# A change to a kernel

A Trainium2 kernel in raw Bass. Each change is traced through the code before it is run; then its result is given, and at the end why.

## The inputs

From the reference program:

~~~python
D_MODEL = 1024
BATCH = 1
SEQ = 512
DEPTH = 2
P_DIM = 256
D_FF = 2816
ML_HEADS = 4
ML_QK_DIM = 64
ML_V_DIM = 128
ML_CHUNK = 64
SW_Q_HEADS = 8
SW_KV_HEADS = 2
SW_HEAD_DIM = 64
WINDOW = 128
REL_BUCKETS = 32
REL_MAX_DIST = 128
EPS = 1e-6
ML_QK_W = ML_HEADS * ML_QK_DIM
ML_V_W = ML_HEADS * ML_V_DIM
SW_Q_W = SW_Q_HEADS * SW_HEAD_DIM
SW_KV_W = SW_KV_HEADS * SW_HEAD_DIM
SPLITS = (ML_QK_W, ML_QK_W, ML_V_W, ML_V_W, ML_HEADS, ML_HEADS, SW_Q_W, SW_KV_W, SW_KV_W, D_MODEL, D_MODEL)
D_IN = 2 * ML_QK_W + 2 * ML_V_W + 2 * ML_HEADS + SW_Q_W + 2 * SW_KV_W + 2 * D_MODEL
CHUNK = 128
D_MIX = D_MODEL
GMLP_HEADS = 4
GMLP_HEAD_DIM = 64
GMLP_W = GMLP_HEADS * GMLP_HEAD_DIM
SSD_HEADS = 6
SSD_HEAD_DIM = 64
SSD_W = SSD_HEADS * SSD_HEAD_DIM
SSD_GROUPS = 2
SSD_STATE = 64
SSD_CONV = 4
SSD_XBC = SSD_W + 2 * SSD_GROUPS * SSD_STATE
MLA_HEADS = 6
MLA_NOPE = 64
MLA_ROPE = 32
MLA_V = 64
MLA_W = MLA_HEADS * MLA_V
MLA_Q_RANK = 384
MLA_KV_RANK = 256
ROPE_BASE = 10000.0
def setup_inputs(seed=0):
    out = dict(first_inputs(seed))
    for name, value in second_inputs(seed + 1).items():
        if name != "x":
            out[name + "_2"] = value
    return out
def setup_inputs(seed=0):
    import zlib
    import numpy as np
    out = dict(_drawn_inputs(seed))
    spreads = {}
    factors = {'b_igate': 64.0,
     'q_norm': 6.9,
     'k_norm': 5.016,
     'sinks': 8.0,
     'ple_norm': 3.348,
     'norm_mix_g_2': 3.145,
     'gmlp_v_norm_g_2': 8.0,
     'gmlp_b_s_2': 8.0,
     'ssd_conv_b_2': 3.773,
     'ssd_norm_g_2': 18.49,
     'mla_q_norm_g_2': 8.0,
     'mla_kv_norm_g_2': 8.0,
     'norm_mlp_g_2': 2.956,
     'final_norm_g_2': 7.833,
     'ssd_d_2': 8.0}
    for name, (base, spread) in spreads.items():
        noise = np.random.default_rng([zlib.crc32(name.encode()), seed]).standard_normal(out[name].shape)
        drawn = base * np.exp(spread * noise) if base else spread * noise
        out[name] = __import__('jax').numpy.asarray(drawn.astype(out[name].dtype))
    for name, factor in factors.items():
        out[name] = (out[name] * factor).astype(out[name].dtype)
    return out
~~~

## The kernel

This version passes the check below. Parts that the changes do not touch are left out, as marked.

~~~python
from contextlib import ExitStack
import concourse.bass as bass
from concourse import mybir
F32 = mybir.dt.float32
F32R = mybir.dt.float32r
BF16 = mybir.dt.bfloat16
ALU = mybir.AluOpType
ACT = mybir.ActivationFunctionType
AX = mybir.AxisListType
P = 128
S = 512
D = 1024
KT = D // P
# ... lines 14 to 18 left out
ML_H = 4
# ... lines 20 to 46 left out
S2_IN, S2_QB, S2_KVB, S2_OUT, S2_MLP = 0, 18, 21, 24, 32
T2_IN, T2_QB, T2_KVB, T2_OUT, T2_MLP = 0, 18, 24, 31, 39
ORDER2 = [0, 1, 2, 3, 7, 8, 9, 10, 11, 12, 13, 14, 15, 16, 17, 4, 5, 6]
U_DT, U_C, U_Z = 9, 10, 15
R_FFN1, R_MIX, R_FFN2, R_PLE, R_MLOUT, R_QN, R_KN, R1 = 0, 8, 16, 24, 32, 36, 37, 38
Q_MIX, Q_MLP, Q_CQ, Q_CKV, Q_SSD, Q_GV, Q_CB, Q_CW, R2 = 0, 8, 16, 19, 21, 24, 26, 31, 51
# ... lines 53 to 59 stand in the diff
class Block1:
    base_slab, slabs, base_tile, tiles = 0, B1_SLABS, 0, B1_TILES
    norms, base_norm = 4, 0
class Block2:
    base_slab, slabs = 2 * B1_SLABS, B2_SLABS
    base_tile, tiles = 2 * B1_TILES, B2_TILES
# ... lines 66 to 68 left out
def at(layer, per_layer, const, i=None, step=0):
    e = const if layer is None else layer * per_layer + const
    return e if i is None else e + i * step
def program(nc, a):
    ctx = ExitStack()
    with ctx:
        cursor = [16512]
        def place(name, shape, dt=F32, offset=None):
            size = 2 if dt == BF16 else 4
            for n in shape[1:]:
                size *= n
            if offset is None:
                offset = cursor[0]
                cursor[0] += (size + 31) // 32 * 32
            return nc.alloc_sbuf_tensor_at(name, shape, dt, offset=offset)
        def sem(name):
            return ctx.enter_context(nc.semaphore(name))
        p2 = place("p2", [P, 2 * R2 + KT])
        small = place("small", [P, 64])
        g_first = small[:, 48:48 + KT]
        d_skip_now = place("d_skip_now", [P, 3])
        dt_now = place("dt_now", [SSD_H, 2])
        b_gate_now = place("b_gate_now", [ML_H, 2])
        pick = place("pick", [P, SSD_H], F32R)
        sinks_now = place("sinks_now", [P, SW_H])
        p1 = place("p1", [P, 2 * R1])
        assert cursor[0] <= 9 * 2048, cursor[0]
        cursor[0] = 9 * 2048
        x_sb = place("x_sb", [P, KT, S])
        xh = place("xh", [P, KT, S], F32R)
        xl = place("xl", [P, KT, S], F32R)
        raw = [place(f"raw{n}", [P, SLAB]) for n in range(RAW_SLOTS)]
        wh = [place(f"wh{n}", [P, SLAB], F32R) for n in range(SPLIT_SLOTS)]
        wl = [place(f"wl{n}", [P, SLAB], F32R) for n in range(SPLIT_SLOTS)]
        tmp_all = place("tmp_all", [P, 4, S])
        tmp = [tmp_all[:, n, :] for n in range(4)]
        p_tok = tmp_all[:, 0:2, :].rearrange("p a (b c) -> p (a b) c", b=2)
        rstd = place("rstd", [P, S])
        rows_hl = place("rows_hl", [P, S], F32R, offset=cursor[0])
        acc = place("acc", [P, S])
        var = place("var", [P, S])
# ... lines 110 to 124 stand in the diff
        pth = place("pth", [P, 2, S], F32R, offset=bias_at)
        ptl = place("ptl", [P, 2, S], F32R, offset=bias_at + 4096)
        rope = place("rope", [P, S], offset=bias_at)
        region = cursor[0]
        assert region % 2048 == 0
        def at_kb(name, kb, shape, dt=F32):
            return place(name, shape, dt, offset=region + int(kb * 1024))
# ... lines 132 to 134 left out
        rows1 = at_kb("rows1", 16, [R1, 2, P])
# ... lines 136 to 140 left out
        toep = place("toep", [P, TOEP], offset=bias_at)
        proj = at_kb("proj", 0, [P, 18, S])
        hah = at_kb("hah", 0, [P, ML_H, S], F32R)
        hal = at_kb("hal", 8, [P, ML_H, S], F32R)
# ... lines 145 to 148 left out
        num_sb = at_kb("num_sb", 50, [P, ML_H, S])
# ... lines 150 to 154 left out
        ml_rows = [at_kb(f"ml_row{n}", 68 + 2 * n, [ML_H, S]) for n in range(4)]
        ml_rows += [at_kb(f"ml_row{4 + n}", 58 + 2 * n, [ML_H, S]) for n in range(5)]
# ... lines 157 to 183 left out
        sd_p = [at_kb("sd_p0", 82, [P, 1280]), place("sd_p1", [P, 1280], offset=bias_at + 2048)]
# ... lines 185 to 193 left out
        assert region + 88 * 1024 <= nc.sbuf_usable_end, (region + 88 * 1024, nc.sbuf_usable_end)
        ident = const[:, C_IDENT:C_IDENT + P]
        mask_qs = const[:, C_MQS:C_MQS + P]
        mask_sq = const[:, C_MSQ:C_MSQ + P]
        tri_st = const[:, C_TRI:C_TRI + P]
        bank = [ctx.enter_context(nc.psum_tensor(f"bank{n}", [P, S], F32)) for n in range(4)]
        mb = ctx.enter_context(nc.psum_tensor("mb", [P, 4, S], F32))
        B4, B5, B6, B7 = (mb[:, n, :] for n in range(4))
        scratch = nc.dram_tensor("toeplitz_rows", [SW_H, P, TOEP], F32, kind="Internal").ap()
# ... lines 203 to 209 stand in the diff
            lg_ready lg_read mx_ready ex_ready share_ready pn_ready pt_ready pt_copied o_ready o_done
            sig_done mixed_ready p_landed p_turned pt_split sg_done half_read ple_added kr_landed
            gv_squared gv_ss gv_inv gv_rs gv_normed gv_turned gv_copied ws_landed ws_turned ws_copied
            gm_psum gm_done conv_done conv_silu z_silu xs_turned xs_copied
            dt_pre dt_log dt_rows_done dcol_turned dcol_copied cb_ready cb_copied abc_ready abc_copied sw_ready
# ... lines 215 to 217 left out
            fin_squared fin_y fin_turned fin_copied fin_scaled stored""".split()
# ... lines 219 to 223 left out
        def tiles_out(B, L, t, i=None, step=0):
            return at(L, B.tiles, B.base_tile + t + 1 + TILE_BANKS, i, step)
        def tiles_in(B, L, t, i=None, step=0):
# ... lines 227 to 233 left out
        def _(sp):
# ... lines 235 to 250 left out
            def ffn(L, wi, wo, n, with_p=False):
# ... lines 252 to 256 left out
                for half in range(2):
# ... lines 258 to 261 left out
                    if with_p and half == 0:
                        need = sp.lower_val(at(L, 2 * FT, 2 * FT))
                        sp.dma_start(p_tok, a["p"][bass.ds(L, 1), 0].rearrange("l (t p) c -> p (l t) c", p=P))\
                          .wait_op(s.hidden_ready, need, "sem-ge").then_inc(s.p_landed, 16)
                    for q in range(8, FT // 2):
                        load(Block1, L, n0 + q, as3(2, S), rows2c(wo, L, q * 2 * P, half * S))
            with sp.Fori(0, 2) as L:
# ... lines 269 to 273 left out
                with nc.allow_non_contiguous_dma("eight columns and parameters of a few bytes"):
                    need = sp.lower_val(L + 1)
                    sp.dma_start(gate_raw[:], cols(a["w_in"], L, GATE_COL, 8)).wait_op(s.gate_split, need, "sem-ge")\
                      .then_inc(s.gate_landed, 16)
# ... lines 278 to 280 left out
                sp.dma_start(sinks_now[:], a["sinks"][bass.ds(L, 1), :].to_broadcast([P, SW_H])).then_inc(s.small_landed, 16)
# ... lines 282 to 300 left out
            with sp.Fori(0, 2) as L:
# ... lines 302 to 305 left out
                for u, tile in enumerate(ORDER2):
                    if u == 4:
# ... lines 308 to 312 left out
                        with nc.allow_non_contiguous_dma("parameters of a few bytes"):
# ... lines 314 to 316 left out
                            for half in range(2):
                                skip = a["ssd_d_2"][bass.ds(L, 1), :].rearrange("l (i two) -> l two i", two=2)[:, half, :]
                                sp.dma_start(d_skip_now[half * 64:half * 64 + 64], skip.to_broadcast([64, 3]))\
# ... lines 320 to 367 left out
        def _(gp):
# ... lines 369 to 374 left out
            gp.sem_inc(s.gate_split, 1)
            gp.wait_ge(s.setup_rel, 2 * 16)
            gp.drain()
            gp.tensor_copy(rel_wide[:], rel[:, :, None].to_broadcast([33, SW_H, TOEP_REP])).then_inc(s.consts_ready, 1)
# ... lines 379 to 388 left out
        def _(pe):
# ... lines 390 to 395 left out
            def three(out, ah, al, bh, bl, first, last, new=False):
                one = pe.matmul(out, ah, bh, start=first, stop=False)
                if new:
                    one.then_inc(s.slab_used, 1)
                pe.matmul(out, ah, bl, start=False, stop=False)
                return pe.matmul(out, al, bh, start=False, stop=last)
# ... lines 402 to 424 left out
            def sum_squares(B, L, k):
                pe.wait_ge(s.ss_ready, half_no(B, L, k, 1))
                pe.matmul(B4, ones[:], acc[:], start=True, stop=True).then_inc(s.ss_psum, 1)
            def first_units(B, L, n, t, k, sum_early=False):
                ready = xl_wait(B, L, k)
                for half in range(2):
                    if half and not sum_early:
                        sum_squares(B, L, k)
                    for u in range(4):
# ... lines 434 to 438 left out
                        for kt in range(4 * half, 4 * half + 4):
# ... lines 440 to 442 left out
                            last = three(out, h[:, c:c + P], l[:, c:c + P], xh[:, kt, :], xl[:, kt, :], kt == 0,
# ... lines 444 to 448 left out
            def picked(h):
                return pick[64:96 + SSD_H, h:h + 1].to_broadcast([32 + SSD_H, P])
            def turn(out, in_, k=P):
                if k == P:
                    return pe.transpose(out, in_, ident)
                return pe.matmul(out, in_, const[0:k, C_IDENT:C_IDENT + k], start=True, stop=True)
            x_banks = [b[:] for b in bank] + [B4, B5, B6, B7]
# ... lines 456 to 466 left out
            for l in range(2):
                turn(B4[:, l * R1:(l + 1) * R1], rows1[:, l, :], R1)
                turn(B4[:, 2 * R1 + l * R2:2 * R1 + (l + 1) * R2], rows2[:, l, :], R2)
            turn(B4[:, 2 * R1 + 2 * R2:2 * R1 + 2 * R2 + KT], rows3[:], KT).then_inc(s.setup_t, 1)
            pe.wait_ge(s.consts_ready, 2)
            pe.wait_ge(s.setup_copied, X_ORDER.index(5) + 1)
            pe.matmul(B5[:, 0:TOEP], rel_wide[:].rearrange("k h r -> k (h r)"), onehot[:], start=True, stop=True)\
              .then_inc(s.rel_psum, 1)
            pe.wait_ge(s.setup_copied, 6)
            def ffn(L, k, n, t, wh_count):
                first_units(Block1, L, n, t, k)
                with pe.Fori(1, FT // 2) as i:
                    for u in range(4):
                        unit(Block1, L, n + u, t + u, xh, xl, i, 4)
                for half in range(2):
                    n0, t0 = n + 2 * FT + half * (FT // 2), t + 2 * FT + 4 * half
                    def down(q, i=None):
                        take_slab(Block1, L, n0 + q, i, 4)
                        h, l = wh[(n0 + q) % SPLIT_SLOTS], wl[(n0 + q) % SPLIT_SLOTS]
                        if half == 0:
                            pe.wait_ge(s.hidden_ready, at(L, 2 * FT, wh_count + 2 * q + 2, i, 8))
                        for kk_ in range(2):
                            kt = 2 * q + kk_ if i is None else i * 8 + (2 * q + kk_)
                            first, end = i is None and q == 0 and kk_ == 0, q == FT // 2 - 1 and kk_ == 1
                            for d in range(4):
# ... lines 492 to 495 left out
                                last = three(out, h[:, c:c + P], l[:, c:c + P], hh[:, kt, :], hl[:, kt, :], first, end,
# ... lines 497 to 506 left out
                            pe.wait_ge(s.p_landed, at(L, 16, 16))
                            for c in range(2):
                                for m in range(NT):
                                    last = turn(mb[:, c, m * P:(m + 1) * P], p_tok[:, m, c * P:(c + 1) * P])
                            last.then_inc(s.p_turned, 1)
            def mlstm(L):
# ... lines 513 to 523 stand in the diff
                    last.then_inc(s.v_turned, 1)
# ... lines 525 to 530 stand in the diff
                for u in range(13, 15):
                    more_in(L, u)
                pe.wait_ge(s.ml_rows_done, at(L, 1, 1))
                for t in range(NT):
                    last = turn(B5[:, ML_H * t:ML_H * t + ML_H], ml_rows[5][:, t * P:(t + 1) * P], ML_H)
                last.then_inc(s.c_turned, 1)
                more_in(L, 15)
                pe.wait_ge(s.emt_done, at(L, 1, 1))
                pe.wait_ge(s.rows_split, at(L, 1, 1))
                def minus_m(pair):
# ... lines 541 to 549 left out
                    else:
                        pe.matmul(B4, sel4[:], var[0:ML_H, :], start=True, stop=True).then_inc(s.bc_ready, 1)
                def scores(pair, j):
                    if j == 0:
                        pe.wait_ge(s.w_ready, at(L, 16, 8 * pair + 8))
                    elif j == 1 and pair:
                        pe.wait_ge(s.num_sq, at(L, ML_H, 2 * pair))
# ... lines 557 to 573 left out
                for pair in range(2):
# ... lines 575 to 583 left out
                    if pair:
                        for j in range(NT):
                            for h in range(ML_H):
                                o = ML_OFF[j]
                                last = pe.matmul(B5[32 * h:32 * h + 32, j * P:S], ones[:, 0:32], ml_p[h][:, o:o + S - j * P],
# ... lines 589 to 592 left out
                pe.wait_ge(s.num_sq, at(L, ML_H, ML_H))
                for h in range(ML_H):
                    last = pe.matmul(B7[32 * h:32 * h + 32, :], ones[:, 0:32], tmp[h][:], start=True, stop=True)
                last.then_inc(s.ml_ss, 1)
            def more_in(L, u):
                unit(Block1, L, S_IN + u, T_IN + u, xh, xl)
            def gate_unit(L, g, half=None):
                n, t = S_GATE + g, T_GATE + g
                if half is None:
                    unit(Block1, L, n, t, xh, xl)
# ... lines 603 to 607 left out
                for kt in range(4 * half, 4 * half + 4):
                    c = kt * P
                    last = three(bank[(Block1.base_tile + t) % TILE_BANKS][:], h[:, c:c + P], l[:, c:c + P], xh[:, kt, :],
                                 xl[:, kt, :], kt == 0, kt == KT - 1, new=kt == 0)
# ... lines 612 to 616 left out
            def swa(L):
                pe.wait_ge(s.qk_squared, at(L, 1, 1))
                for u, sel in ((0, C_SEL0), (4, C_SELK), (1, C_SEL), (2, C_SEL), (3, C_SEL)):
                    r = 32 * (u % 4)
                    last = pe.matmul(B6[r:r + 32, :], const[:, sel:sel + 32], qk_sq[:, u, :], start=u < 4, stop=u > 0)
# ... lines 622 to 625 left out
                for h in range(ML_H):
                    rows = slice(32 * h, 32 * h + 32)
                    pe.matmul(mb[:, h, :], const[rows, C_IDENT + 32 * h:C_IDENT + 32 * h + 1].to_broadcast([32, P]), acc[rows, :],
                              start=True, stop=True).then_inc(s.ml_bc, 1)
                gate_unit(L, 8)
                def root_broadcast(n):
                    u, r = QK_ORDER[n], 32 * (QK_ORDER[n] % 4)
                    back = C_BACKK if u == 4 else C_BACK
                    pe.matmul(mb[:, QK_BANK[n], :], const[r:r + 32, back:back + P], var[r:r + 32, :], start=True, stop=True)\
                      .then_inc(s.qk_bc, 1)
                pe.wait_ge(s.qk_rs, at(L, 1, 1))
                pe.wait_ge(s.ml_bc_read, at(L, ML_H, ML_H))
# ... lines 638 to 806 left out
            def ssd(L):
# ... lines 808 to 836 left out
                pe.wait_ge(s.rows_split, at(L, 1, 3))
# ... lines 838 to 876 left out
            def mla(L):
# ... lines 878 to 968 left out
                for part in range(2):
                    if part:
                        pe.wait_ge(s.ao_done, at(L, 3, 3))
                    for u in range(4):
# ... lines 973 to 978 left out
                        for kt in range(5, KT) if part else range(5):
                            c = kt * P
                            last = three(out, w[:, c:c + P], wlow[:, c:c + P], xh[:, kt, :], xl[:, kt, :], kt == 0,
# ... lines 982 to 986 left out
            for L in range(2):
# ... lines 988 to 992 left out
                for j in range(4, KT):
                    unit(B, L, S2_OUT + j, T2_OUT + j, xh, xl)
                for half in range(2):
# ... lines 996 to 998 left out
                    with pe.Fori(1 - half, HALF2 // 4) as i:
                        for u in range(4):
                            unit(B, L, n0 + u, t0 + u, xh, xl, i, 4)
                    for dh in range(2):
                        n1, t1 = n0 + HALF2 + 8 * dh, t0 + HALF2 + 4 * dh
                        def down(q, i=None):
                            take_slab(B, L, n1 + q, i, 4)
                            h, l = wh[(n1 + q) % SPLIT_SLOTS], wl[(n1 + q) % SPLIT_SLOTS]
                            if dh == 0:
                                pe.wait_ge(s.hidden_ready,
                                           at(L, FT2, 4 * FT + half * HALF2 + 2 * q + 2, i, 8))
                            for kk_ in range(2):
                                kt = 2 * q + kk_ if i is None else i * 8 + (2 * q + kk_)
                                first, end = i is None and q == 0 and kk_ == 0, q == 7 and kk_ == 1
                                for d in range(4):
# ... lines 1014 to 1017 left out
                                    last = three(out, h[:, c:c + P], l[:, c:c + P], hh[:, kt, :], hl[:, kt, :],
# ... lines 1019 to 1037 left out
            for t in range(NT):
                last = pe.matmul(mb[:, 0, t:t + 1], acc[:, t * P:(t + 1) * P], ones[:, 0:1], start=True, stop=True)
            last.then_inc(s.ss_psum, 1)
        @block.scalar
        def _(act):
            def round_hi(B, L, n, i=None, step=0):
# ... lines 1044 to 1052 left out
                act.activation(wh[n % SPLIT_SLOTS][:], raw[n % RAW_SLOTS][:], ACT.Copy).then_inc(s.hi_ready, 1)
# ... lines 1054 to 1057 left out
            def square_half(B, L, k, half):
# ... lines 1059 to 1061 left out
                act.activation(tmp_all[:], x_sb[:, 4 * half:4 * half + 4, :], ACT.Square).then_inc(s.sq_ready, 1)
            def norm(B, L, k, n):
# ... lines 1064 to 1069 left out
                act.activation(rstd[:], var[:], ACT.Sqrt).then_inc(s.rstd_ready, 1)
                if n is not None:
                    ahead(B, L, n + 1, 3)
            def ffn(L, k, n, t, silu0):
                norm(Block1, L, k, n)
                def pair(f, i=None):
                    act.wait_ge(s.tile_evacuated, tiles_out(Block1, L, t + 2 * f, i, 4))
                    act.activation(tmp[f % 2][:], tmp[f % 2][:], ACT.Silu).then_inc(s.silu_done, 1)
# ... lines 1078 to 1083 left out
                        round_hi(Block1, L, n + 2 * f + 1 + AHEAD, i, 4)
                n0 = n + 2 * FT
                with act.Fori(0, 3) as i:
                    ahead(Block1, L, n0, 4, i, 4)
                square_half(Block1, L, k + 1, 0)
                with act.Fori(3, 5) as i:
# ... lines 1090 to 1095 stand in the diff
                act.wait_ge(s.gate_pre, at(L, 1, 1))
                act.activation(e1[:], fp[:], ACT.Abs)
                act.drain()
                act.activation(e2[:], e1[:], ACT.Exp, scale=-1.0)
                act.drain()
                act.activation(e1[:], e2[:], ACT.Ln, bias=1.0).then_inc(s.log1p, 1)
                ahead(Block1, L, S_IN + 12, 3)
                act.wait_ge(s.ml_rows_done, at(L, 1, 1))
                act.activation(var[0:ML_H, :], ml_rows[7][:], ACT.Exp, scale=-1.0).then_inc(s.emt_done, 1)
                ahead(Block1, L, S_IN + 15, 1)
                def weights(h):
                    act.wait_ge(s.bc_copied, at(L, ML_H, h + 1))
# ... lines 1108 to 1120 left out
                for pair in range(2):
# ... lines 1122 to 1125 left out
                    for h in range(2 * pair, 2 * pair + 2):
                        act.wait_ge(s.head_done, at(L, ML_H, h + 1))
# ... lines 1128 to 1131 left out
                act.activation(acc[:], B5, ACT.Abs).then_inc(s.abs_done, 1)
                ahead(Block1, L, S_GATE + 5, 1)
            def swa(L):
# ... lines 1135 to 1138 left out
                act.activation(acc[:], acc[:], ACT.Sqrt).then_inc(s.ml_rs, 1)
                act.wait_ge(s.qk_inv, at(L, 1, 1))
                act.activation(var[:], var[:], ACT.Sqrt).then_inc(s.qk_rs, 1)
                act.wait_ge(s.ml_bc_read, at(L, ML_H, ML_H))
                act.activation(hah[:], num_sb[:], ACT.Copy).then_inc(s.ha_rounded, 1)
                ahead(Block1, L, S_GATE + 8, 1)
                gates(L, 0)
                for b in range(8):
# ... lines 1147 to 1156 left out
                    for i in range(SW_G):
                        last = act.activation(lg[:, b % 2, i, lo:2 * P], lg[:, b % 2, i, lo:2 * P], ACT.Copy,
# ... lines 1159 to 1161 left out
            def gates(L, branch):
# ... lines 1163 to 1166 left out
            def gated(L):
                ahead(Block1, L, S_A + 2, 2)
                gates(L, 1)
# ... lines 1170 to 1173 left out
            def ple(L):
# ... lines 1175 to 1179 left out
                act.activation(ple_sb[:], bank[T_PLE % TILE_BANKS][:], ACT.Copy).then_inc(s.tile_evacuated, 1)
                ahead(Block1, L, S_PLE + 1, 1)
                act.wait_ge(s.inv_var, norm_no(Block1, L, 3))
                act.activation(rstd[:], var[:], ACT.Sqrt).then_inc(s.rstd_ready, 1)
# ... lines 1184 to 1198 left out
            for dst, r0, n, name in ((rows1, R_MIX, 8, "mix_norm"),
# ... lines 1200 to 1205 left out
            act.dma_start(rows1[R_MLOUT:R_MLOUT + ML_H, :, :], a["ml_out_norm"].rearrange("l h c -> h l c"))\
# ... lines 1207 to 1214 left out
            act.dma_start(const[:, P:CONSTS], a["const_pack"][:, P:CONSTS]).then_inc(s.setup_const, 16)
            act.dma_start(sel4[:], a["sel4"]).then_inc(s.setup_const, 16)
            def copy_x(j):
                act.activation(x_sb[:, j, :], x_banks[j], ACT.Copy).then_inc(s.setup_copied, 1)
# ... lines 1219 to 1255 left out
            def ssd(L):
# ... lines 1257 to 1280 left out
                def products(j):
                    c0 = 2 * P if j == 3 else 0
                    for g in range(2):
                        act.wait_ge(s.cb_ready, at(L, 8, 2 * j + g + 1 if j < 2 else 8))
                        act.activation(cb[g][j], mb[:, 2 + g, c0:c0 + S - j * P], ACT.Copy).then_inc(s.cb_copied, 1)
# ... lines 1286 to 1309 left out
            def mla(L):
# ... lines 1311 to 1325 left out
                for t in range(NT):
                    n = T2_KVB + 3 + t
                    act.wait_ge(s.tile_ready, tiles_in(Block2, L, n))
                    act.activation(v_tok[:, t, :, 0:64],
                                   bank[(Block2.base_tile + n) % TILE_BANKS][:, 0:6 * 64].rearrange("p (h c) -> p h c", h=MLA_H),
                                   ACT.Copy, scale=small[:, 56 + t:57 + t]).then_inc(s.tile_evacuated, 1)
# ... lines 1332 to 1336 left out
                for c in range(NT * MLA_H):
# ... lines 1338 to 1346 left out
                    if c == 10:
                        act.wait_ge(s.y_scaled, at(L, 1, 1))
                        act.activation(xh[:, 2:5, :], tmp_all[:, 1:4, :], ACT.Copy).then_inc(s.y_rounded, 1)
# ... lines 1350 to 1371 left out
            for j in range(4):
                act.activation(y_sb[0][:, j, :], x_sb[:, j, :], ACT.Copy, scale=last_gain(j)).then_inc(s.fin_y, 1)
            act.wait_ge(s.ss_ready, half_no(Last, None, 0, 0))
            for j in range(4, KT):
                act.wait_ge(s.tile_evacuated, tiles_out(Block2, 1, T2_MLP + 2 * (HALF2 + 8) - KT + j))
                act.activation(tmp[j - 4][:], x_sb[:, j, :], ACT.Square).then_inc(s.fin_squared, 1)
                act.activation(y_sb[1][:, j - 4, :], x_sb[:, j, :], ACT.Copy, scale=last_gain(j)).then_inc(s.fin_y, 1)
# ... lines 1379 to 1381 left out
            for t in range(NT):
                act.wait_ge(s.fin_turned, NT + t + 1)
                act.activation(out_tok[:, t, S:2 * S], bank[t][:], ACT.Copy, scale=small[:, 4 + t:5 + t]).then_inc(s.fin_scaled, 1)
        @block.vector
        def _(dve):
            def split(hi, lo, src):
                dve.tensor_copy(hi, src)
                dve.drain()
                return dve.tensor_tensor(lo, src, hi.bitcast(F32), ALU.subtract)
# ... lines 1391 to 1399 left out
            def split_rows(rows, n, sign):
# ... lines 1401 to 1403 left out
                dve.scalar_tensor_tensor(out=lo, in0=rows, scalar=sign, in1=hi.bitcast(F32), op0=ALU.mult, op1=ALU.subtract)\
                   .then_inc(s.rows_split, 1)
            def x_times_gain(j, g):
                x = x_sb[:, j, :]
                dve.tensor_scalar(xh[:, j, :], x, g[:, j:j + 1], None, ALU.mult)
                dve.drain()
                dve.scalar_tensor_tensor(out=xl[:, j, :], in0=x, scalar=g[:, j:j + 1],
                                         in1=xh[:, j, :].bitcast(F32), op0=ALU.mult, op1=ALU.subtract)\
                   .then_inc(s.xl_ready, 1)
            def sum_half(B, L, k, half):
# ... lines 1414 to 1416 left out
                last = dve.tensor_tensor((acc, var)[half][:], tmp[0][:], tmp[1][:], ALU.add)
                if half:
                    dve.drain()
                    last = dve.tensor_tensor(acc[:], acc[:], var[:], ALU.add)
# ... lines 1421 to 1427 left out
            def norm(B, L, k, g):
# ... lines 1429 to 1437 left out
                invert(var[:], B4, 1.0 / D).then_inc(s.inv_var, 1)
            def scaled_tile(B, L, k, t, out, i=None, step=0, rows=(0, P), inc=1):
                dve.wait_ge(s.rstd_ready, norm_no(B, L, k))
                return read_tile(B, L, t, out, rstd, i, step, rows, inc)
            def add_x(B, L, t, j, scale=1.0, inc=1):
                dve.wait_ge(s.tile_ready, tiles_in(B, L, t))
                dve.scalar_tensor_tensor(out=x_sb[:, j, :], in0=bank[(B.base_tile + t) % TILE_BANKS][:], scalar=scale,
                                         in1=x_sb[:, j, :], op0=ALU.mult, op1=ALU.add).then_inc(s.tile_evacuated, inc)
# ... lines 1446 to 1451 left out
            dve.tensor_copy(p1[:], B4[:, 0:2 * R1])
            dve.tensor_copy(p2[:], B4[:, 2 * R1:2 * R1 + 2 * R2 + KT])
            dve.wait_ge(s.rel_psum, 1)
            dve.tensor_scalar(toep[:], B5[:, 0:TOEP], -1.0, None, ALU.mult).then_inc(s.toep_row, 1)
# ... lines 1456 to 1458 left out
            def ffn(L, k, g, g_next, t, silu0):
                norm(Block1, L, k, g)
                def pair(f, i=None):
# ... lines 1462 to 1465 left out
                    dve.wait_ge(s.silu_done, at(L, 2 * FT, silu0 + f + 1, i, 2))
# ... lines 1467 to 1469 left out
                    split(hh[:, j, :], hl[:, j, :], us[:]).then_inc(s.hidden_ready, 1)
# ... lines 1471 to 1473 left out
                if k == 2:
                    dve.wait_ge(s.p_turned, at(L, 1, 1))
                    for c in range(2):
                        last = split(pth[:, c, :], ptl[:, c, :], mb[:, c, :])
# ... lines 1478 to 1481 left out
                        first_half(Block1, L, k + 1, g_next)
            def mlstm(L):
                fp, ig, e1, e2, fc, cc, mm, mt, lf = ml_rows
                if L == 0:
                    dve.wait_ge(s.setup_const, 2 * 16)
                    dve.tensor_copy(pick[:], const[:, C_PICK:C_PICK + SSD_H])
                dve.memset(rows_hl[64:P, :].bitcast(F32), 0.0)
                dve.wait_ge(s.gates_psum, at(L, 1, 1))
                dve.tensor_tensor(ig[:], B4[0:ML_H, :], rstd[0:ML_H, :], ALU.mult)
                dve.tensor_tensor(fp[:], B4[32:32 + ML_H, :], rstd[32:32 + ML_H, :], ALU.mult)
                dve.drain()
                dve.tensor_scalar(ig[:], ig[:], b_gate_now[:, 0:1], None, ALU.add)
                dve.tensor_scalar(fp[:], fp[:], b_gate_now[:, 1:2], None, ALU.add).then_inc(s.gate_pre, 1)
                def v_copy(t):
                    dve.wait_ge(s.v_turned, at(L, 5, t + 1))
                    dve.tensor_copy(mv_tok[:, t, :], mb[:, (t + 1) % 4, :]).then_inc(s.v_copied, 1)
                for t in range(3):
                    v_copy(t)
                dve.drain()
                dve.tensor_scalar(lf[:], fp[:], 0.0, None, ALU.min)
                dve.drain()
                dve.wait_ge(s.log1p, at(L, 1, 1))
                dve.tensor_tensor(lf[:], lf[:], e1[:], ALU.subtract)
                dve.drain()
                dve.tensor_tensor_scan(fc[:], ones[0:ML_H, 0:1].to_broadcast([ML_H, S]), lf[:], 0.0, ALU.mult, ALU.add)
                dve.drain()
                dve.tensor_tensor(cc[:], ig[:], fc[:], ALU.subtract)
# ... lines 1509 to 1511 left out
                dve.tensor_tensor(mt[:], mm[:], fc[:], ALU.add).then_inc(s.ml_rows_done, 1)
                split_rows(mm[:], ML_H, -1.0)
# ... lines 1514 to 1517 left out
                dve.tensor_copy(c_col[:].rearrange("p t h -> p (t h)"), B5[:, 0:NT * ML_H]).then_inc(s.c_copied, 1)
                more_in(L, 15)
                def minus_m(h):
                    dve.wait_ge(s.bc_ready, at(L, ML_H + 1, h + 1))
                    row = mb[:, h % 2, :].rearrange("p (t q) -> p t q", t=NT)
                    dve.tensor_tensor(neg_md[h % 2][:].rearrange("p (t q) -> p t q", t=NT), row,
                                      mask_sq[:, None, :].to_broadcast([P, NT, P]), ALU.add).then_inc(s.bc_copied, 1)
# ... lines 1525 to 1537 left out
                for pair in range(2):
# ... lines 1539 to 1548 left out
                    for h in range(2 * pair, 2 * pair + 2):
                        dve.wait_ge(s.pv_done, at(L, 5, h + 1))
                        dve.scalar_tensor_tensor(out=num_sb[:, h, :], in0=mb[:, 2 + h % 2, :],
                                                 scalar=p1[:, L * R1 + R_MLOUT + h:L * R1 + R_MLOUT + h + 1],
# ... lines 1553 to 1556 left out
                dve.wait_ge(s.bc_ready, at(L, ML_H + 1, ML_H + 1))
                dve.tensor_tensor(acc[:], acc[:], B4, ALU.max)
                dve.drain()
                dve.scalar_tensor_tensor(out=acc[:], in0=acc[:], scalar=EPS, in1=acc[:], op0=ALU.mult, op1=ALU.mult)
# ... lines 1561 to 1564 left out
                dve.scalar_tensor_tensor(out=acc[:], in0=B7, scalar=1.0 / P, in1=acc[:], op0=ALU.mult, op1=ALU.add)
                dve.drain()
                dve.reciprocal(acc[:], acc[:]).then_inc(s.ml_inv, 1)
# ... lines 1568 to 1574 left out
            def swa(L):
                dve.wait_ge(s.qk_ss, at(L, 1, 1))
                dve.tensor_scalar(var[:], B6, 1.0 / 64, EPS, ALU.mult, ALU.add).then_inc(s.qk_read, 1)
                dve.drain()
                dve.reciprocal(var[:], var[:]).then_inc(s.qk_inv, 1)
                dve.tensor_scalar(small[:, 0:1], p1[:, L * R1 + R_QN:L * R1 + R_QN + 1], -0.125, None, ALU.mult)
                gate_tile(L, 7)
                for h in range(ML_H):
                    dve.wait_ge(s.ml_bc, at(L, ML_H, h + 1))
                    dve.tensor_tensor(num_sb[:, h, :], num_sb[:, h, :], mb[:, h, :], ALU.mult).then_inc(s.ml_bc_read, 1)
                gate_tile(L, 8)
                for n, u in enumerate(QK_ORDER):
                    gain = small[:, 0:1] if u < 4 else p1[:, L * R1 + R_KN:L * R1 + R_KN + 1]
                    dve.wait_ge(s.qk_bc, at(L, 5, n + 1))
                    dve.scalar_tensor_tensor(out=proj[:, 12 + u, :], in0=proj[:, 12 + u, :], scalar=gain,
# ... lines 1590 to 1624 left out
                for b in range(8):
# ... lines 1626 to 1644 left out
                    split(hbh[:, 2 * g:2 * g + 2, n * P:(n + 1) * P], hbl[:, 2 * g:2 * g + 2, n * P:(n + 1) * P], src)\
                        .then_inc(s.o_done, 1)
            def gated(L):
                for j in range(4, KT):
                    a_tile(L, j)
                for j in range(KT):
# ... lines 1651 to 1656 left out
                    split(mh[:, j, :], ml[:, j, :], ga[:]).then_inc(s.mixed_ready, 1)
                for j in range(KT):
                    add_x(Block1, L, T_OUT + j, j)
                    if j == 3:
                        first_half(Block1, L, 2, p1[:, L * R1 + R_FFN2:L * R1 + R_FFN2 + KT])
            def ple(L):
                norm(Block1, L, 3, p1[:, L * R1 + R_PLE:L * R1 + R_PLE + KT])
                def gate_tile(j):
                    scaled_tile(Block1, L, 3, T_PLE + 1 + j, gate_sg[:, j, :], inc=2 if j == KT - 1 else 1)
                def gated_embedding(j):
# ... lines 1667 to 1670 left out
                    last = dve.tensor_tensor(x_sb[:, j, :], x_sb[:, j, :], ple, ALU.add)
# ... lines 1672 to 1678 left out
                g_next = p2[:, Q_MIX:Q_MIX + KT] if L else p1[:, R1 + R_FFN1:R1 + R_FFN1 + KT]
# ... lines 1680 to 1685 left out
                for j in range(4, KT):
                    if j < KT - 1:
                        gate_tile(j + 1)
                    gated_embedding(j)
            for L in range(2):
                ffn(L, 0, p1[:, R1 + R_FFN1:R1 + R_FFN1 + KT] if L else g_first, p1[:, L * R1 + R_MIX:L * R1 + R_MIX + KT], T_FFN1, 0)
# ... lines 1692 to 1698 stand in the diff
                dve.wait_ge(s.toep_in, at(L, 16, 16))
                swa(L)
                gated(L)
                ffn(L, 2, p1[:, L * R1 + R_FFN2:L * R1 + R_FFN2 + KT], p1[:, L * R1 + R_PLE:L * R1 + R_PLE + KT], T_FFN2, FT)
                ple(L)
            def more_in2(L, u):
# ... lines 1705 to 1721 left out
            def gmlp(L):
# ... lines 1723 to 1727 left out
                invert(tmp[0][:], B4, 1.0 / (2 * P)).then_inc(s.gv_inv, 1)
                dve.wait_ge(s.ws_turned, at(L, 1, 1))
                dve.tensor_tensor(ws_t[:], B7.rearrange("p (h t) -> p h t", h=4),
                                  tri_st[:, None, :].to_broadcast([P, 4, P]), ALU.mult).then_inc(s.ws_copied, 1)
# ... lines 1732 to 1757 left out
            def query_scale(L):
                dve.wait_ge(s.c_rs, at(L, 1, 1))
                dve.scalar_tensor_tensor(out=acc[:], in0=tmp[3][:], scalar=-MLA_SCALE, in1=rope[:], op0=ALU.mult, op1=ALU.mult)
                dve.drain()
            def query(L, h):
                read_tile(Block2, L, T2_QB + h, q_all[h][:], acc)
            def ssd(L):
# ... lines 1765 to 1776 left out
                dve.scalar_tensor_tensor(out=var[0:SSD_H, :], in0=pre, scalar=0.0, in1=e1, op0=ALU.max, op1=ALU.add)
                dve.tensor_scalar(small[0:SSD_H, 2:3], small[0:SSD_H, 1:2], -1.0, None, ALU.mult)
                dve.drain()
                dve.tensor_scalar(tmp[0][0:SSD_H, :], var[0:SSD_H, :], small[0:SSD_H, 2:3], None, ALU.mult)
                dve.drain()
                dve.tensor_tensor_scan(acc[0:SSD_H, :], ones[0:SSD_H, 0:1].to_broadcast([SSD_H, S]), tmp[0][0:SSD_H, :], 0.0,
                                       ALU.mult, ALU.add).then_inc(s.dt_rows_done, 1)
                dve.drain()
                split_rows(acc[0:SSD_H, :], SSD_H, 1.0)
                more_in2(L, U_C + 1)
                dve.wait_ge(s.dcol_turned, at(L, 1, 1))
                dve.tensor_scalar(a_col[:].rearrange("p t h -> p (t h)"), B5[:, 0:NT * SSD_H], -1.0, None, ALU.mult)
                dve.tensor_copy(dt_col[:].rearrange("p t h -> p (t h)"), B5[:, 64:64 + NT * SSD_H]).then_inc(s.dcol_copied, 1)
                dve.drain()
                def decays(h):
                    dve.wait_ge(s.abc_ready, at(L, SSD_H, h + 1))
                    dve.tensor_tensor(tmp[h % 2][:].rearrange("p (t q) -> p t q", t=NT),
                                      mb[:, h % 2, :].rearrange("p (t q) -> p t q", t=NT),
                                      mask_sq[:, None, :].to_broadcast([P, NT, P]), ALU.add).then_inc(s.abc_copied, 1)
# ... lines 1796 to 1860 left out
            def mla(L):
# ... lines 1862 to 1870 left out
                for i in range(3):
# ... lines 1872 to 1874 left out
                    dve.tensor_tensor(k_all[0:64, 2 * i, :], src[0:64, :], var[0:64, :], ALU.mult)
                    dve.tensor_tensor(k_all[0:64, 2 * i + 1, :], src[64:P, :], var[64:P, :], ALU.mult)\
# ... lines 1877 to 1889 left out
                def scan_split():
                    dve.wait_ge(s.y_rounded, at(L, 1, 1))
                    dve.tensor_tensor(xl[:, 2:5, :], tmp_all[:, 1:4, :], xh[:, 2:5, :].bitcast(F32), ALU.subtract)\
                       .then_inc(s.ssd_done, 1)
                def head_scaled(h):
# ... lines 1895 to 1899 left out
                    dve.tensor_tensor(o_tok[:, :, h * 64:h * 64 + 64], head[:, :, 0:64],
                                      share[:, :, None].to_broadcast([P, NT, 64]), ALU.mult).then_inc(s.ao_scaled, 1)
                def pair_split(i):
                    dve.wait_ge(s.ot_ready, at(L, 3, i + 1))
                    split(xh[:, 5 + i, :], xl[:, 5 + i, :], mb[:, 3, :]).then_inc(s.ao_done, 1)
# ... lines 1905 to 1907 left out
                for c in range(blocks):
# ... lines 1909 to 1914 left out
                    if c in (8, 16):
                        k = c // 8 - 1
                        split(xh[:, k, :], xl[:, k, :], proj2[:, k, :]).then_inc(s.ssd_done, 1)
# ... lines 1918 to 1923 left out
            for L in range(2):
# ... lines 1925 to 1937 left out
                for half in range(2):
                    t0 = T2_MLP + half * (HALF2 + 8)
                    with dve.Fori(0, HALF2 // 4) as i:
                        for f in range(4):
# ... lines 1942 to 1947 left out
                            split(hh[:, j, :], hl[:, j, :], tb[:]).then_inc(s.hidden_ready, 1)
# ... lines 1949 to 1952 left out
            def more_squares(j):
                dve.wait_ge(s.fin_squared, j - 3)
                last = dve.tensor_tensor(acc[:], acc[:], tmp[j - 4][:], ALU.add)
# ... lines 1956 to 1975 left out
def constants(np):
    pack = np.zeros((P, CONSTS), np.float32)
    r = np.arange(P)
    pack[:, C_IDENT:C_IDENT + P] = np.eye(P)
    for half in range(2):
# ... lines 1981 to 1986 stand in the diff
    pack[:, C_MQS:C_MQS + P] = np.where(r[None, :] <= r[:, None], 0.0, NEG)
    pack[:, C_MSQ:C_MSQ + P] = np.where(r[None, :] >= r[:, None], 0.0, NEG)
    for h in range(SSD_H):
        pack[h::32, C_PICK + h] = 1.0
    pack[:, C_TRI:C_TRI + P] = r[None, :] >= r[:, None]
# ... lines 1992 to 2002 left out
    return {"const_pack": pack, "sel4": sel4, "onehot": onehot, "rope_pack": rope}
# ... lines 2004 to 2023 left out
~~~

## The check

Each version is built for the chip and then run in the instruction-level simulator with its race detector on. The run must end, and the outputs must be finite and agree with the reference within bounds. A version can fail by a data race, a semaphore race, a deadlock, NaN or inf, wrong values, a read of memory that it has not written, or a refusal by the build. The simulator fills memory that was never written with NaN and refuses most reads of bytes that still belong to an earlier tile. The race detector takes semaphore waits and drains, with what follows from them, as order. Queue order serves between TensorE's matmuls and transposes, except in the row-tile case below; on another engine it does not order a compute instruction's write after an earlier compute instruction's read, whatever the distance. It also counts as data races, when nothing orders them, two engines on one PSUM bank and 32-partition quadrant, reads included; two matmuls from different row tiles of one tiling mode into one bank and quadrant; and two Pool instructions in which different Q7 cores both read or both write the same 16 partitions, the cores being counted from each operand's start partition. A wait on an engine's compute instruction covers its earlier compute instructions. Most reads of SBUF or PSUM bytes last written under another tensor's name are refused, padding included.

## Change 1, to the kernel above

~~~diff
--- before.py
+++ after.py
@@ -53,7 +53,7 @@
 C_IDENT, C_ROT, C_KEYS, C_BACKK, C_MQS, C_MSQ, C_TRI, C_BACK = [P * n for n in range(8)]
 C_PICK = C_ROT
 C_SEL = C_ROT + MLA_D
-C_SEL0, C_SELK = C_KEYS, C_KEYS + 32
+C_SEL0, C_SELK, C_GATES = C_KEYS, C_KEYS + 32, C_KEYS + 64
 CONSTS = 8 * P
 TOEP = 384
 TOEP_REP = P // SW_H
@@ -110,15 +110,14 @@
         const = place("const", [P, CONSTS])
         ones = place("ones", [P, P])
         union = cursor[0]
-        gate_h = place("gate_h", [P, 2, KT, ML_H], F32R)
-        gate_l = place("gate_l", [P, 2, KT, ML_H], F32R)
+        gate_w = place("gate_w", [P, KT + 3, 8])
         gate_raw = place("gate_raw", [P, KT, 8])
         sel4 = place("sel4", [ML_H, P])
         mask16 = place("mask16", [P, 2, P], BF16, offset=union)
         a_col = place("a_col", [P, NT, SSD_H], offset=union + 1024)
         dt_col = place("dt_col", [P, NT, SSD_H], offset=union + 1024 + 96)
         c_col = place("c_col", [P, NT, ML_H])
-        assert cursor[0] <= 63 * 2048 and union + 1280 <= cursor[0]
+        assert max(cursor[0], union + 1280) <= 63 * 2048
         cursor[0] = 63 * 2048
         bias_at = cursor[0]
         bias = place("bias", [P, SW_H, 2 * P])
@@ -203,7 +202,7 @@
         names = """split_done slab_used hi_ready tile_ready tile_evacuated setup_first setup_const setup_rows setup_rel
             setup_read setup_t setup_copied rel_psum toep_row toep_out toep_in consts_ready
             x_final sq_ready ss_ready ss_psum inv_var rstd_ready xl_ready
-            silu_done hidden_ready gate_landed gate_split gates_psum gate_pre log1p ml_rows_done rows_split emt_done
+            silu_done hidden_ready gate_landed gate_split gate_groups groups_copied gates_psum gate_pre log1p ml_rows_done rows_split emt_done
             v_turned v_copied c_turned c_copied bc_ready bc_copied w_ready sc_ready p_ready pv_done abs_done
             head_done num_sq ml_ss ml_inv ml_rs ml_bc ml_bc_read mo_done ha_rounded ha_ready
             qk_squared qk_ss qk_read qk_inv qk_rs qk_bc qk_bc_read kk_copied
@@ -513,11 +512,12 @@
                 pe.wait_ge(s.setup_const, 2 * 16)
                 pe.wait_ge(s.gate_split, at(L, 1, 2))
                 pe.wait_ge(s.inv_var, norm_no(Block1, L, 1))
-                gates = [b[:].rearrange("p g k c -> p (g k c)") for b in (gate_h, gate_l)]
-                for k in range(KT):
-                    last = three(B4[0:32 + ML_H, :], gates[0][:, ML_H * k:ML_H * k + 32 + ML_H],
-                                 gates[1][:, ML_H * k:ML_H * k + 32 + ML_H], xh[:, k, :], xl[:, k, :], k == 0, k == KT - 1)
-                last.then_inc(s.gates_psum, 1)
+                for i in range(2):
+                    for g in range(4):
+                        k = 2 * g + i
+                        last = pe.matmul(B4[32 * g:32 * g + 32, :], gate_w[:, k:k + 4, :].rearrange("p k c -> p (k c)"),
+                                         x_sb[:, k, :], start=i == 0, stop=i == 1)
+                last.then_inc(s.gate_groups, 1)
                 def v_turns(t):
                     for j in range(4):
                         last = turn(mb[:, (t + 1) % 4, j * P:(j + 1) * P], proj[:, 4 + j, t * P:(t + 1) * P])
@@ -525,6 +525,9 @@
                 pe.wait_ge(s.tile_evacuated, tiles_out(Block1, L, T_IN + 7))
                 for t in range(3):
                     v_turns(t)
+                pe.wait_ge(s.groups_copied, at(L, 1, 1))
+                pe.matmul(B4[0:32 + ML_H, :], const[:, C_GATES:C_GATES + 32 + ML_H], var[:], start=True, stop=True)\
+                  .then_inc(s.gates_psum, 1)
                 more_in(L, 12)
                 pe.wait_ge(s.gate_pre, at(L, 1, 1))
                 v_turns(3)
@@ -1090,6 +1093,8 @@
                     ahead(Block1, L, n0, 4, i, 4)
                 ahead(Block1, L, n0 + 20, 2)
             def mlstm(L):
+                act.wait_ge(s.gate_groups, at(L, 1, 1))
+                act.activation(var[:], B4, ACT.Copy).then_inc(s.groups_copied, 1)
                 act.wait_ge(s.tile_evacuated, tiles_out(Block1, L, T_IN + 11))
                 act.activation(proj[:, 8:12, :], proj[:, 8:12, :], ACT.Sigmoid).then_inc(s.mo_done, 1)
                 fp, ig, e1, e2 = ml_rows[0:4]
@@ -1692,7 +1697,11 @@
                 norm(Block1, L, 1, p1[:, L * R1 + R_MIX:L * R1 + R_MIX + KT])
                 dve.wait_ge(s.small_landed, at(L, 3 * 16, 3 * 16))
                 dve.wait_ge(s.gate_landed, at(L, 16, 16))
-                split(gate_h[:], gate_l[:], gate_raw[:].rearrange("p k (g c) -> p g k c", g=2)).then_inc(s.gate_split, 1)
+                if L == 0:
+                    dve.memset(gate_w[:, KT:KT + 3, :], 0.0)
+                gain = p1[:, L * R1 + R_MIX:L * R1 + R_MIX + KT]
+                dve.tensor_tensor(gate_w[:, 0:KT, :], gate_raw[:], gain[:, :, None].to_broadcast([P, KT, 8]), ALU.mult)\
+                   .then_inc(s.gate_split, 1)
                 for u in range(12):
                     more_in(L, u)
                 mlstm(L)
@@ -1981,6 +1990,7 @@
         pack[64 * half:64 * half + 64, C_SEL + half:C_SEL + 32:2] = 1.0
         pack[64 * half:64 * half + 64, C_SEL0 + half:C_SEL0 + 32:4] = 1.0
         pack[64 * half:64 * half + 64, C_SELK + 2 + half:C_SELK + 32:4] = 1.0
+        pack[:, C_GATES + 32 * half:C_GATES + 32 * half + 4] = r[:, None] % 32 == 4 * half + r[None, 0:4]
         pack[half::32, C_BACK + 64 * half:C_BACK + 64 * half + 64] = 1.0
         pack[2 + half::32, C_BACKK + 64 * half:C_BACKK + 64 * half + 64] = 1.0
     sel4 = (np.arange(ML_H)[:, None] == r[None, :] // 32).astype(np.float32)
~~~

### Trace

1. The diff, hunk by hunk.
   - Constants: C_GATES = C_KEYS + 64.
   - SBUF: `gate_h`/`gate_l` become `gate_w` [P, 11, 8] fp32. `gate_raw`, `sel4` and `c_col` move down, and the assert is reworded.
   - Semaphores: `gate_groups` and `groups_copied` are added.
   - PE: the 24 F32R gate matmuls become 8 fp32 matmuls into four quadrants of B4. After the v turns, one matmul of `const` with `var` goes into B4[0:36].
   - ACT: B4 is copied to `var`.
   - DVE: a memset of `gate_w[:, 8:11]` at L=0, then gate_raw × gain.
   - Host: a selection pattern at C_GATES.

2. Layout in bytes from `union`.
   - `gate_w` takes 11·8·4 = 352, so 0..352. `gate_raw` takes 256, so 352..608. `sel4` is 608..1120 and `c_col` (64 bytes) is 1120..1184.
   - Fixed aliases: mask16 0..512, a_col 1024..1120, dt_col 1120..1216.
   - The old cursor ended at union+1344 and passed the assert. The new maximum is union+1280, so the assert holds.

3. Do the new overlaps bite?
   - `c_col` now shares bytes with `dt_col`. `c_col` is written and read in `mlstm` of Block1. `dt_col` is written in `ssd` of Block2, after both Block1 layers, and each is read under its own name after its own write.
   - `sel4` overlaps `a_col` only in 1024..1120. It is used in Block1 and `a_col` in Block2; the old addresses overlapped there too.
   - mask16 now touches `gate_w` and part of `gate_raw`. Its writer is in left-out lines. No printed Block1 line writes it, so nothing printed shows a conflict.

4. `gate_w` slices: k = 2g + i gives 0, 2, 4, 6 for i=0 and 1, 3, 5, 7 for i=1. The last slice is 7:11, which ends exactly at 11. Columns 0..7 of each slice are the eight gate columns of tile k. The others belong to later tiles or to the zero pad. Every byte is written: 0:8 by `tensor_tensor` each layer, 8:11 by the memset at L=0, and no printed line touches the pad before L=1. The memset precedes the instruction that increments `gate_split`, so PE's wait covers it.

5. PSUM accumulation: the order is g=0..3 with start=True, then g=0..3 with start=False, stop=True. Does one group's start clear another's bits? The Trainium skill's PSUM page puts the zero region at bank × the quadrants written. Each output is exactly one quadrant, 32g..32g+31, so the four open groups are independent. All use K=128, hence the same row tile, and `B5[32 * h:32 * h + 32, ...]` uses the same shape of output.

6. Values.
   - After the copy, var[32g+c] holds gate c summed over tiles 2g and 2g+1.
   - The pattern for half=0 sets columns 0..3 where r%32 is 0..3. For half=1 it sets columns 32..35 where r%32 is 4..7. The matmul therefore gives input gates in rows 0..3 and forget gates in rows 32..35, each summed over four quadrants.
   - DVE reads `B4[0:ML_H, :]` as `ig` and `B4[32:32 + ML_H, :]` as `fp`, and the old split used `(g c)` with g=2, so the order matches. Rows 8..31 are finite and have weight 0.
   - The columns used are C_KEYS+64..99, clear of SEL0 at 0..31, SELK at 32..63 and C_BACKK at the next block. Lines 1992 to 2002 are left out.

7. Gain: formerly xh + xl = x·gain met raw weights. Now raw `x_sb` meets weight·gain, with gain R_MIX of layer L indexed by the same partition and tile. `rstd` is still applied afterwards. The product is the same, in fp32.

8. `x_sb` ordering: its last writers before the gates are DVE `add_x` instructions, earlier on DVE than `gate_split`. PE waits `at(L, 1, 2)`: 2 at L=0 (the Pool's 1 plus DVE's 1) and 3 at L=1. The next `x_sb` writes are in `gated`, after DVE has waited on `gates_psum`. The gate_raw DMA for L=1 waits for `gate_split` 2, which follows the DVE read.

9. B4 ordering: DVE's norm read is covered by `inv_var`, waited before the eight matmuls. ACT reads after `gate_groups`. PE writes B4 again only after `groups_copied`. Turns t=0..2 use (t+1)%4 = banks 1, 2, 3 of mb, not B4. Turn 3 uses bank 0, which is B4, after `gate_pre`, so after DVE's reads. No bank × quadrant is shared at once.

10. `var`: is ACT's new write ordered after ACT's own earlier `act.activation(rstd[:], var[:], ACT.Sqrt)`? Queue order does not serve for this write after read. A chain is needed: the Sqrt increments `rstd_ready`, and DVE waits for it in `scaled_tile` before evacuating the in-projection tiles. PE's units 4 to 11 reuse four banks and wait on those evacuations. `mlstm` begins its `more_in` calls at 12, so those units precede the gates; their call lines are left out, but `tile_evacuated` T_IN+7 is needed by v turns and T_IN+11 by ACT. `gate_groups` therefore follows the Sqrt, and ACT waits for it. The hazard closes through rstd_ready → tile_evacuated → gate_groups.

11. Later uses of `var`: PE's selection matmul reads it before `gates_psum`. ACT's Exp into var[0:4] waits for `ml_rows_done`, which DVE gives after `gates_psum`, so both the read and ACT's own earlier write are ordered. DVE's write in `swa` is later still. `rows_hl` aliases `acc`, not `var`, so its memset does not touch the copy.

12. Deadlock: PE's route to `gate_groups` needs `setup_const`, `gate_split`, `inv_var` and units up to 11. ACT formerly stopped at the same place for T_IN+11, which needs unit 11 as well, so those slabs were already rounded. ACT then copies and PE proceeds. DVE waits for `gates_psum` before `v_copy`, while PE's turns 0..2 do not need gates. The turns' banks are free as before. PE's unit 12 comes after the matmul DVE needs. No cycle appears.

13. Semaphores and legality: each new semaphore has one incrementer and one waiter, thresholds 1 and 2. Both fp32 operand pairs match in dtype. ACT's PSUM read and SBUF write are legal. `C_GATES` bytes land under `setup_const` 2·16, which is the full count of both DMAs.

14. Forecast: the riskiest new access is ACT's write of `var` after its own Sqrt read, closed by the rstd_ready chain. Residual doubt lies in mask16's writer and the left-out constants. The version is expected to pass.

Verdict before the run: it passes the check (chance of passing: 82 in 100).

### Result

The version passed the check. It also gave the right result on a Trainium2 chip.

## Why change 1 passed

A near version failed with a data race:

~~~text
RaceCondition: Single-core race (core 0)
WRITE(acc_73) without proper synchronization with prior op WRITE(rows_hl_72) which is DVE instruction #184, but this WRITE is only synchronized with DVE instructions through #178.
Prior Instruction I-16174 : DVE Memset out=[dt.float32@rows_hl_72_set+32768:[[512, 64], [1, 512]]] mode=Const constant=0 
Current Instruction I-13883 : ACT Activation wait:S[gate_groups]>=1 out=[dt.float32@acc_73_set:[[512, 128], [1, 512]]] in=[dt.float32@mb_set:[[2048, 128], [1, 512]], 0, 1, 0] func=ActivationFunctionType.Copy  update:S[groups_copied]++1
~~~

From that version to this one:

~~~diff
--- before.py
+++ after.py
@@ -527,5 +527,5 @@
                     v_turns(t)
                 pe.wait_ge(s.groups_copied, at(L, 1, 1))
-                pe.matmul(B5[0:32 + ML_H, :], const[:, C_GATES:C_GATES + 32 + ML_H], acc[:], start=True, stop=True)\
+                pe.matmul(B4[0:32 + ML_H, :], const[:, C_GATES:C_GATES + 32 + ML_H], var[:], start=True, stop=True)\
                   .then_inc(s.gates_psum, 1)
                 more_in(L, 12)
@@ -1095,5 +1095,5 @@
             def mlstm(L):
                 act.wait_ge(s.gate_groups, at(L, 1, 1))
-                act.activation(acc[:], B4, ACT.Copy).then_inc(s.groups_copied, 1)
+                act.activation(var[:], B4, ACT.Copy).then_inc(s.groups_copied, 1)
                 act.wait_ge(s.tile_evacuated, tiles_out(Block1, L, T_IN + 11))
                 act.activation(proj[:, 8:12, :], proj[:, 8:12, :], ACT.Sigmoid).then_inc(s.mo_done, 1)
@@ -1493,6 +1493,6 @@
                 dve.memset(rows_hl[64:P, :].bitcast(F32), 0.0)
                 dve.wait_ge(s.gates_psum, at(L, 1, 1))
-                dve.tensor_tensor(ig[:], B5[0:ML_H, :], rstd[0:ML_H, :], ALU.mult)
-                dve.tensor_tensor(fp[:], B5[32:32 + ML_H, :], rstd[32:32 + ML_H, :], ALU.mult)
+                dve.tensor_tensor(ig[:], B4[0:ML_H, :], rstd[0:ML_H, :], ALU.mult)
+                dve.tensor_tensor(fp[:], B4[32:32 + ML_H, :], rstd[32:32 + ML_H, :], ALU.mult)
                 dve.drain()
                 dve.tensor_scalar(ig[:], ig[:], b_gate_now[:, 0:1], None, ALU.add)
~~~

The most exposed new access is ACT's full-width copy of B4, which needs SBUF scratch while DVE is also working. `rows_hl` is placed with `offset=cursor[0]` and `acc` is placed next, so the two share bytes.

DVE runs `dve.memset(rows_hl[64:P, :].bitcast(F32), 0.0)` before its wait on `gates_psum`. In the near version ACT copied into `acc` after waiting only on `gate_groups`. That wait covers DVE through #178, while the memset is #184, so the two writes were unordered. Had the memset landed between the copy and PE's read, it would have zeroed partitions 64 to 127 of the sums; that outcome was not run.

`act.activation(var[:], B4, ACT.Copy)` writes bytes of another tensor and so avoids the memset. DVE's earlier `invert(var[:], B4, 1.0 / D)` is covered by PE's `inv_var` wait. ACT's earlier Sqrt read is covered through `rstd_ready` and the tile evacuations. The later Exp into `var[0:ML_H, :]` waits for `ml_rows_done`, which DVE gives after `gates_psum`.

The deciding rule comes from the check and the message: writes to the same bytes by two engines need a semaphore path between them. The move from B5 to B4 is not what the message names. B4 is reused only after `groups_copied`, and the Trainium skill's PSUM page confines each start to the bank and quadrants written.

The trace in hindsight. The forecast was right. Steps 10 and 11 decided it: they order the `var` copy after the Sqrt read and before the Exp, and step 11 notes that "`rows_hl` aliases `acc`, not `var`", the exact fault of the near version.

Recounted, the layout is `gate_w` 352 bytes, `gate_raw` to 608, `sel4` to 1120, `c_col` to 1184, with `union + 1280` as the maximum. The last weight slice is 7:11, and v turn 3 uses bank 0.

Step 3 left `mask16` (0 to 512) open over the pad at 256 to 352, which is written only at L=0; the pass settles this for the simulator and the chip run gave the right result. Step 6 left lines 1992 to 2002 open, and step 10 leaned on the left-out call lines of units 4 to 11; the pass settles both for this check.

To carry over. When a change parks an intermediate in an existing scratch tensor, list it and every tensor that shares bytes with it, and check that their reads and writes, including an early memset on another engine, are ordered with the new write, and their writes with its read, by semaphore waits or drains and what follows from them.
